# A change to a kernel

A Trainium2 kernel in raw Bass. Each change is traced through the code before it is run; then its result is given, and at the end why.

## The inputs

From the reference program:

~~~python
D_MODEL = 1024
BATCH = 1
SEQ = 1024
DEPTH = 2
N_META = 16
A_HEADS = 8
HEAD_DIM = 64
A_WIDTH = A_HEADS * HEAD_DIM
KV_RANK = 256
IDX_HEADS = 4
IDX_DIM = 64
TOPK_MAX = 256
Q_BLOCK = 128
ROPE_THETA = 500000.0
ROT_DIM = HEAD_DIM // 4
B_HEADS = 8
B_HEAD_DIM = 64
B_WIDTH = B_HEADS * B_HEAD_DIM
DECAY_LORA = 64
AAA_LORA = 64
MV_LORA = 32
GATE_LORA = 160
GN_EPS = 64e-5
FFN_HIDDEN = 4 * D_MODEL
NORM_EPS = 1e-6
A_COLS = A_WIDTH + KV_RANK + IDX_HEADS * IDX_DIM + IDX_DIM + IDX_HEADS
B_COLS = 3 * B_WIDTH + DECAY_LORA + AAA_LORA + GATE_LORA
IN_COLS = A_COLS + B_COLS
kernel_name = "hymba_dsa_rwkv7_hybrid_trunk"
~~~

The reference program's inputs, by name, type and shape:

~~~text
x: float32 [1, 1024, 1024]
meta_tokens: float32 [16, 1024]
norm_mix_pre: float32 [2, 1024]
norm_mix_post: float32 [2, 1024]
norm_ffn_pre: float32 [2, 1024]
norm_ffn_post: float32 [2, 1024]
w_in: float32 [2, 1024, 2916]
mu_shift: float32 [2, 1824]
kv_norm: float32 [2, 256]
w_uk: float32 [2, 256, 64]
w_uv: float32 [2, 256, 64]
idx_k_norm_g: float32 [2, 64]
idx_k_norm_b: float32 [2, 64]
time_w0: float32 [2, 512]
time_w2: float32 [2, 64, 512]
time_a0: float32 [2, 512]
time_a2: float32 [2, 64, 512]
time_g2: float32 [2, 160, 512]
time_k_k: float32 [2, 512]
time_k_a: float32 [2, 512]
time_r_k: float32 [2, 512]
ln_x_w: float32 [2, 512]
ln_x_b: float32 [2, 512]
w_in_vmix: float32 [1, 1024, 32]
mu_vmix: float32 [1, 32]
time_v0: float32 [1, 512]
time_v2: float32 [1, 32, 512]
w_o: float32 [2, 1024, 1024]
w_up: float32 [2, 1024, 4096]
w_down: float32 [2, 4096, 1024]
~~~

## The kernel

This version passes the check below. Parts that the changes do not touch are left out, as marked.

~~~python
from contextlib import ExitStack, contextmanager
import numpy as np
import concourse.bass as bass
from concourse import mybir
F32 = mybir.dt.float32
I32 = mybir.dt.int32
U8 = mybir.dt.uint8
ALU = mybir.AluOpType
ACT = mybir.ActivationFunctionType
P = 128
D = 1024
KT = D // P
SEQ, META = 1024, 16
T = SEQ + META
DEPTH = 2
SLICES, SW = 3, 348
W = SLICES * SW
CH = 64
NCH = -(-T // CH)
ZW = NCH * CH
# ... lines 21 to 34 left out
LEVELS = 6
Z_MISC, Z_KI, Z_QI, Z_C, Z_Q, Z_R, Z_K, Z_V, Z_LORA, Z_XG = 0, 1, 2, 4, 6, 10, 14, 18, 22, 23
NZ = 24
ORDER = [Z_KI, Z_QI, Z_QI + 1, Z_MISC, Z_C, Z_C + 1, *range(Z_Q, NZ)]
PLAIN = (Z_KI, Z_QI, Z_QI + 1, Z_C, Z_C + 1, *range(Z_Q, Z_Q + 4))
FOUND = 27
UNITS = NZ + KT + MT_FFN + KT * (FFN // D)
# ... lines 42 to 47 left out
CONSTS = dict(ident=P, ones=P, blockmean=P, center=P, rot=P, causal=P, ident2=CH, strict=CH, inv0=CH, inv0t=CH,
              levels=(LEVELS - 1) * CH, incl=CH, nincl=CH, reset=ZW, shifts=31, eps=2)
# ... lines 50 to 94 left out
SQ0 = Z0
assert WS0 + 4 * W <= H0
KEY0 = Z0 + Z_C * ZW
VAL0 = Z0 + (Z_C + 1) * ZW
SM0 = U0
PT0 = SM0 + 4 * W
PTW = 2 * (NQB - 1) * P
assert PT0 + 2 * PTW <= Z0 and NQB * P <= PTW
ATT0 = TAIL0 + 2 * P
QX0 = ATT0 + 4 * P
assert QX0 + P <= TAIL0 + 1048
def chunk_buffers():
    spaces = [[X_S0 + 4 * ZW, Z0], [Z0 + Z_KI * ZW, Z0 + (Z_KI + 1) * ZW],
              [Z0 + Z_LORA * ZW, Z0 + (Z_LORA + 1) * ZW], [X_KK0 + 4 * ZW, ARENA],
              [ARENA, ARENA + 2 * W]]
    sizes = dict(kr0=512, kr1=512, bh=256, kh=256, vh=256, vk=512, bm=256, abt=256, akt=256, m=256, mt=256,
                 x=256, off=256, u=256, s=256, ep0=4 * (CH + 1), ep1=4 * (CH + 1), en=256,
                 lb=256, lk=256)
    at = {}
    for name, n in sizes.items():
        space = next(s for s in spaces if s[0] + n <= s[1])
        at[name] = space[0]
        space[0] += n
    return at
CB = chunk_buffers()
def constants():
    c = np.zeros((P, NC_), np.float32)
    def put(name, a):
        c[:, CCOL[name]:CCOL[name] + a.shape[1]] = a
    i = np.arange(P)
    row, col = np.meshgrid(i, i, indexing="ij")
    same = (row // CH) == (col // CH)
    put("ident", (row == col))
    put("ones", np.ones((P, P)))
    put("blockmean", same / HEAD)
    put("center", (row == col) - same / HEAD)
# ... lines 131 to 136 left out
    put("causal", np.where(col <= row, 0.0, MASKED))
    s, t = np.meshgrid(i % CH, np.arange(CH), indexing="ij")
    put("ident2", s == t)
    put("strict", s < t)
    put("inv0", -1.0 * ((t % 2 == 0) & (s == t + 1)))
    put("inv0t", -1.0 * ((s % 2 == 0) & (t == s + 1)))
    lev = [((t >> n) % 2 == 1) & ((s >> n) == (t >> n) - 1) for n in range(1, LEVELS)]
    put("levels", np.concatenate(lev, axis=1))
    j = np.arange(CH)
    incl = ((i % CH)[:, None] <= j[None])
    put("incl", incl)
    put("nincl", -1.0 * incl)
    put("reset", np.broadcast_to(np.arange(ZW) % CH != 0, (P, ZW)))
    put("shifts", np.broadcast_to(np.arange(30, -1, -1, dtype=np.int32), (P, 31)).copy().view(np.float32))
    put("eps", np.broadcast_to(np.array([NORM_EPS, GN_EPS], np.float32), (P, 2)))
# ... lines 152 to 165 left out
class Tally:
    def __init__(self, eng, sems, **credit):
        self.eng, self.sems, self.n, self.i, self.per = eng, sems, dict(credit), None, {}
    def value(self, name, more=0):
        n = self.n[name] + more
        return self.i * self.per.get(name, 0) + n if self.i is not None and self.per.get(name, 0) else n
    def next(self, name, more=1):
        self.n[name] = self.n.get(name, 0) + more
        return self.value(name)
    def skip(self, name, more):
        self.n[name] = self.n.get(name, 0) + more
    @contextmanager
    def loop(self, times, **per):
        start = dict(self.n)
        with self.eng.Fori(0, times) as i:
            self.i, self.per = i, per
            for name in per:
                self.n.setdefault(name, 0)
            yield i
            self.i, self.per = None, {}
        for name, n in self.n.items():
            was = start.get(name, 0)
            assert n - was == per.get(name, 0), (name, n - was, per.get(name, 0))
            self.n[name] = was + times * (n - was)
def trunk(nc, h_in, units, small, params, consts, rope, heads, out):
    with ExitStack() as ctx:
        def sb(name, cols, dt=F32):
            return ctx.enter_context(nc.sbuf_tensor(name, [P, cols], dt))
        arena = sb("arena", ARENA)
# ... lines 195 to 202 left out
        ps = ctx.enter_context(nc.psum_tensor("ps", [P, 8, 512], F32))
# ... lines 204 to 206 left out
        names = (
            "dve_done", "act_done",
# ... lines 209 to 211 left out
            "tile_out", "z_ready",
            "sq_ready", "sq_used", "root_ready", "u_ready", "h_ready", "mix_ready",
# ... lines 214 to 219 left out
            "lora_in", "lora_ready", "lora_out", "kk_in", "kk_sq", "kk_sums", "kk_max", "kk_inv", "kk_ready", "kk_out", "heads_in",
            "rwkv_in", "scan_ready", "exp_ready", "bd_ready", "gram_ready", "turned_ready", "pairs_ready", "km_out", "m_ready", "mt_ready", "x_ready", "x_out",
            "mx_ready", "w_ready", "w_out", "u_mm", "u_out", "s_ready", "s_out", "y_out", "rwkv_done",
            "mean_ready", "gn_sq", "gn_inv", "bonus_in", "bonus_ready", "gate_ready", "gate_out", "spread_ready", "post_used")
        S = {n: ctx.enter_context(nc.semaphore(n)) for n in names}
# ... lines 225 to 237 left out
        def const(name):
            return cst[:, CCOL[name]:CCOL[name] + CONSTS[name]]
# ... lines 240 to 244 left out
        def cb(name, n):
            at = CB[name]
            return arena[:, at:at + n] if at < ARENA else ax("cos", at - ARENA, n)
        def cb4(name, n=CH):
            return cb(name, 4 * n).rearrange("p (g n) -> p g n", g=4)
        def bank4(b, n=P, c0=0):
            return ps[:, b, c0:c0 + 4 * n].rearrange("p (g n) -> p g n", g=4)
        def over4(ap):
            return ap.unsqueeze(1).broadcast_to([P, 4, ap.shape[1]])
        ident = const("ident")
        eps_norm, eps_gn = const("eps")[:, 0:1], const("eps")[:, 1:2]
# ... lines 256 to 349 left out
        def _(sp):
            def source(at):
# ... lines 352 to 355 left out
                first = l * UNITS + NZ + KT
                return first + KT * q + i if i < KT else first + MT_FFN + SQUARES * (i - KT) + q
# ... lines 358 to 367 left out
        def _(pool):
            w = Tally(pool, S)
# ... lines 370 to 375 left out
            for l in range(DEPTH):
# ... lines 377 to 387 left out
                def add_shifted(n):
                    dst = z(ORDER[n])[:, 1:W]
                    pool.wait_ge(S["stage_in"], w.next("stage_in"))
                    nc.gpsimd.tensor_tensor(dst, dst, stage[:, 0:W - 1], ALU.add).then_inc(S["z_ready"], 1)
# ... lines 392 to 401 left out
                def weight_sums(l, q, j):
# ... lines 403 to 409 left out
                    for i, x, y, op in ((1, quarter(b, 0), quarter(b, 1), ALU.add),
                                        (2, w_sum(p, 1), quarter(a, 0), ALU.subtract),
                                        (3, quarter(a, 0), quarter(b, 0), ALU.subtract),
                                        (4, quarter(a, 1), w_sum(p, 2), ALU.subtract)):
# ... lines 414 to 441 left out
                dma(head_room, heads, "heads_in")
# ... lines 443 to 447 left out
                dma(head_room, heads, "heads_in")
# ... lines 449 to 470 left out
        def _(pe):
            w = Tally(pe, S)
            mm = nc.tensor.matmul
            def project(count, rhs, first, group=1, ready=None):
                tiles_in = max(2, RING // group)
                visits = tiles_in * group // RING
                with w.loop(count // tiles_in, tile_out=tiles_in) as i:
                    for j in range(tiles_in):
                        pe.wait_ge(S["tile_out"], w.next("tile_out"))
                        b = SLICES * (j % 2)
                        for g in range(group):
                            u = j * group + g
                            pe.wait_ge(landed[u % RING], i * (16 * visits) + 16 * ((first + u) // RING + 1))
                            for k in range(KT):
                                if ready:
                                    pe.wait_ge(S[ready[0]], ready[1] + ready[2][k])
# ... lines 487 to 492 left out
            def norm_sums(count, sq, b=0):
                for k in range(count):
                    pe.wait_ge(S["sq_ready"], w.next("sq_ready"))
                    for s in range(SLICES):
                        ins = mm(ps[:, b + s, 0:SW], const("ones"), sq[k % 2][:, slice_(s)],
                                 start=(k == 0), stop=(k == count - 1))
                    ins.then_inc(S["sq_used"], 1)
            def one(lhs, src, b, wait, done):
# ... lines 501 to 503 left out
                ins.then_inc(S[done], 1)
            def unit(l, n, extra=()):
                name, first = f"u{n}", l * UNITS + n
                r, b = first % RING, tri_bank(name)
                if tri_out(l, name) > 1:
                    pe.wait_ge(tri(name), tri_out(l, name) - 1)
                pe.wait_ge(landed[r], 16 * (first // RING + 1))
# ... lines 511 to 537 left out
            def seven(l, q, j):
# ... lines 539 to 546 left out
                def product(i, lhs, rhs, sums=0, weights=0, ready=None):
# ... lines 548 to 554 left out
                    for k in range(KT // 2):
                        if ready:
                            pe.wait_ge(S["u_ready"], ready + k)
                        for s in range(2):
                            ins = mm(acc_at(n)[:, s], lhs[:, k * P:(k + 1) * P], rhs(k)[:, s * HALF:(s + 1) * HALF],
                                     start=(k == 0), stop=(k == KT // 2 - 1))
                    ins.then_inc(S["products"], 1)
                for k in (a, b):
                    pe.wait_ge(landed[k], 16 * ((l * UNITS + pos) // RING + 1))
                first = 2 * KT * l + KT + 1 if fresh and q == 0 else None
                product(0, quarter(a, 0), lambda k: upper(k, 0), sums=1 if q else 0, ready=first)
                product(1, quarter(a, 1), lambda k: lower(k, 0), sums=3 if q else 0, ready=first and first + 4)
                product(2, w_sum(p, 2), t_(2), sums=4, weights=2)
                product(3, w_sum(p, 3), lambda k: upper(k, 1), sums=5, weights=3)
                product(4, w_sum(p, 1), t_(1), weights=1)
                product(5, quarter(b, 1), t_(4), sums=6)
                product(6, w_sum(p, 4), lambda k: lower(k, 1), weights=4)
            def pe_chunk(w, odd):
                bh, kh, vh, m, mt, x, off, bm, akt, s_, u_, lb, lk = (
                    cb4(n) for n in ("bh", "kh", "vh", "m", "mt", "x", "off", "bm", "akt", "s", "u", "lb", "lk"))
                kr = cb4("kr%d" % odd, P)
                kap, rt = kr[:, :, 0:CH], kr[:, :, CH:P]
# ... lines 577 to 588 stand in the diff
                    heads(col(6, g, n=P), bh[:, g], kr[:, g])
                    ins = heads(col(1, g), kap[:, g], bh[:, g])
                ins.then_inc(S["gram_ready"], 1)
                for g in range(4):
                    heads(col(2, g), vh[:, g], ident2)
                    heads(col(2, g, 256), kh[:, g], ident2)
                    ins = heads(col(5, g), bh[:, g], ident2)
                ins.then_inc(S["turned_ready"], 1)
                pe.wait_ge(S["y_out"], w.next("y_out"))
                for g in range(4):
# ... lines 599 to 643 stand in the diff
            pe.wait_ge(S["consts_in"], 32)
            for l in range(DEPTH):
                base = l * UNITS
                norm_sums(KT, sq_at)
                unit(l, 0)
                unit(l, 1)
                out_of(l, "u0")
                turn(l, "center", const("center"), z(Z_KI))
                unit(l, 2)
                pe.wait_ge(S["ki_sq"], l + 1)
                turn(l, "kivar", const("blockmean"), ki_sq)
                pe.wait_ge(S["small_in"], 32 * (l + 1))
                turn(l, "rot_qi0", const("rot"), z(Z_QI))
                unit(l, 3)
                turn(l, "rot_qi1", const("rot"), z(Z_QI + 1))
                pe.wait_ge(S["ki_normed"], l + 1)
                turn(l, "rot_ki", const("rot"), z(Z_KI))
# ... lines 661 to 673 left out
                for k in range(2):
                    for s in range(SLICES):
                        ins = mm(ps[:, b + s, 0:SW], const("ones"), zsq[k][:, slice_(s)], start=(k == 0), stop=(k == 1))
# ... lines 677 to 698 left out
                turn(l, "rot_q0", const("rot"), z(Z_Q))
                out_of(l, "u7")
                turn(l, "rot_q1", const("rot"), z(Z_Q + 1))
                unit(l, 10)
                out_of(l, "u8")
                turn(l, "rot_q2", const("rot"), z(Z_Q + 2))
                out_of(l, "u9")
                turn(l, "rot_q3", const("rot"), z(Z_Q + 3))
                unit(l, 11)
                out_of(l, "key")
                turn(l, "rot_key", const("rot"), key)
# ... lines 710 to 714 left out
                for u in range(len(jobs) + 2):
# ... lines 716 to 757 left out
                    if ends(u - 2):
# ... lines 759 to 763 left out
                        for g in range(1 if b == packed else 4):
                            for r in range(2):
                                col = 0 if b == packed else 2 * g + r
                                ins = mm(ps[HEAD * r:HEAD * (r + 1), 4 + turned % 2, g * P:(g + 1) * P],
                                         sums[:, col:col + 1].broadcast_to([P, HEAD]), ident, start=True, stop=True)
# ... lines 769 to 797 left out
                for g in range(4):
                    one(head_spread(g), head_rows, SLICES * (g % 2), "kk_out", "kk_ready")
# ... lines 800 to 803 left out
                for g in range(4):
                    if g >= 2:
                        pe.wait_ge(S["post_used"], used + g - 1)
                    for s in range(SLICES):
                        ins = mm(ps[:, SLICES * (g % 2) + s, 0:SW], const("blockmean"), yv(g)[:, slice_(s)],
# ... lines 809 to 818 left out
                for g in range(4):
# ... lines 820 to 824 left out
                    for s in range(SLICES):
                        ins = mm(ps[:, SLICES * (1 - g % 2) + s, 0:SW], const("blockmean"),
# ... lines 827 to 848 left out
                project(KT, lambda k: tile(X_A0, k, W, ZW) if k < 4 else yv(k - 4), base + NZ,
                        ready=("mix_ready", 5 * l, (1, 1, 1, 1, 2, 3, 4, 5)))
# ... lines 851 to 857 left out
        def _(act):
            w = Tally(act, S)
            go = nc.scalar.activation
            nc.scalar.sem_inc(S["tile_out"], 2)
            nc.scalar.sem_inc(S["pt_out"], 2)
            nc.scalar.sem_inc(S["lora_out"], 2)
            nc.scalar.sem_inc(S["y_out"], 1)
            for name, n in (("tile_out", 2), ("pt_out", 2), ("lora_out", 2)):
                w.skip(name, n)
            def root(n, b=0):
                act.wait_ge(S["sq_used"], w.value("sq_used", 2))
                go(thirds(rstd), banks(b), ACT.Sqrt, bias=eps_norm, scale=1.0 / n).then_inc(S["root_ready"], 1)
            def squares(count, src, sq, n, b=0, ready=False, landed=False):
                for k in range(count):
                    if landed:
                        act.wait_ge(h_landed[k], 16)
                    if ready:
                        act.wait_ge(S["h_ready"], w.next("h_ready"))
                    act.wait_ge(S["sq_used"], w.next("sq_used"))
                    go(sq[k % 2], src(k), ACT.Square).then_inc(S["sq_ready"], 1)
                root(n, b)
            def copies(count, dst, func=ACT.Copy, group=1):
                with w.loop(count // 2, unit_done=2 * group, tile_out=2) as i:
                    for j in range(2):
                        act.wait_ge(S["unit_done"], w.next("unit_done", group))
                        go(thirds(dst(i * 2 + j)), banks(SLICES * j), func).then_inc(S["tile_out"], 1)
                        w.skip("tile_out", 1)
            def plain(l, n):
                name = f"u{n}"
                act.wait_ge(S["unit_done"], l * (NZ + KT) + n + 1)
                go(thirds(z(ORDER[n])), banks(tri_bank(name)), ACT.Copy).then_inc(tri(name), 1)
            def shifted(l, n):
                name, j = f"u{n}", ORDER[n]
                act.wait_ge(S["unit_done"], l * (NZ + KT) + n + 1)
                go(thirds(z(j)), banks(tri_bank(name)), ACT.Copy, scale=omm[:, j:j + 1])
# ... lines 893 to 895 left out
                go(thirds(stage), banks(tri_bank(name)), ACT.Copy, scale=par(l, "mu", j)).then_inc(tri(name), 1)
                act.wait_ge(tri(name), tri_out(l, name))
                act.sem_inc(S["stage_in"], 1)
            def relus(l, js):
                for j in js:
# ... lines 901 to 905 left out
                    go(relu[j % 4][0:rows(b), 0:kn], ps[0:rows(b), 6 + j % 2, 0:kn], ACT.Relu).then_inc(S["relu_ready"], 1)
            def turned_out(l, name, j):
                act.wait_ge(S["virt_done"], virt_at(l, name))
                if j >= 2:
                    act.wait_ge(S["roped"], 5 * l + j - 1)
                go(thirds(rope_tmp[j % 2]), banks(tri_bank(name)), ACT.Copy).then_inc(tri(name), 1)
                act.wait_ge(tri(name), tri_out(l, name))
                act.sem_inc(S["turned"], 1)
            def act_factors(w, i, odd):
                cs = four(X_S0, ZW)[:, :, bass.ds(i * CH, CH)]
                go(cb4("ep%d" % odd, CH + 1)[:, :, 1:], cs, ACT.Exp, scale=-DECAY)
                go(cb4("en", CH), cs, ACT.Exp, scale=DECAY).then_inc(S["exp_ready"], 1)
            def act_chunk(w, i, odd, last=False):
                act.wait_ge(S["turned_ready"], w.next("turned_ready"))
# ... lines 920 to 938 stand in the diff
            for l in range(DEPTH):
                squares(KT, h_at, sq_at, D, ready=l > 0, landed=l == 0)
                if l:
                    act.wait_ge(S["h_stored"], 16 * KT * 2)
                plain(l, 0)
                plain(l, 1)
                act.wait_ge(S["virt_done"], virt_at(l, "center"))
                go(thirds(z(Z_KI)), banks(tri_bank("center")), ACT.Copy)
                go(thirds(ki_sq), banks(tri_bank("center")), ACT.Square).then_inc(tri("center"), 1)
                act.wait_ge(tri("center"), tri_out(l, "center"))
                act.sem_inc(S["ki_sq"], 1)
                plain(l, 2)
                act.wait_ge(S["virt_done"], virt_at(l, "kivar"))
                go(thirds(ki_rstd), banks(tri_bank("kivar")), ACT.Sqrt, bias=eps_norm, scale=1.0).then_inc(tri("kivar"), 1)
# ... lines 953 to 959 left out
                for k in range(2):
                    act.wait_ge(tri(f"u{4 + k}"), tri_out(l, f"u{4 + k}"))
                    go(zsq[k], z(Z_C + k), ACT.Square).then_inc(S["act_done"], 1)
# ... lines 963 to 967 left out
                go(thirds(c_rstd), banks(tri_bank("csq")), ACT.Sqrt, bias=eps_norm, scale=1.0 / KV).then_inc(tri("csq"), 1)
# ... lines 969 to 975 left out
                go(thirds(key), banks(tri_bank("key")), ACT.Copy).then_inc(tri("key"), 1)
                c = tri_bank("val")
                go(val[:, 0:8, :], ps[:, c, :].rearrange("p (b d) -> p b d", d=HEAD), ACT.Copy)
                go(val[0:rows(8), 8, :], ps[0:rows(8), c + 1, 0:HEAD], ACT.Copy).then_inc(tri("val"), 1)
# ... lines 980 to 992 left out
                w.skip("unit_done", NZ)
                turned = 0
                for u in range(len(jobs) + 2):
                    if 1 <= u <= len(jobs):
                        b, g = jobs[u - 1]
                        for r in members(b):
                            for k0, kc in turns(b):
                                act.wait_ge(S["pt_ready"], w.next("pt_ready"))
                                kn = rows(k0 + kc - 1)
                                go(pt(u - 1, r)[0:kn, k0:k0 + kc, :],
                                   ps[0:kn, 4 + turned % 2, 0:kc * P].rearrange("p (k q) -> p k q", q=P),
                                   ACT.Copy).then_inc(S["pt_out"], 1)
                                turned += 1
                    if ends(u - 2):
# ... lines 1007 to 1010 left out
                        go(rinv[:, 0:n], ps[:, 4 + turned % 2, 0:n], ACT.Copy).then_inc(S["pt_out"], 1)
                        turned += 1
                    if u < len(jobs):
                        b, g = jobs[u]
                        for r in members(b):
# ... lines 1016 to 1018 left out
                            go(x, x, ACT.Exp, scale=-1.0, bias=stat[:, at:at + 1],
                               accum_out=stat[:, c:c + 1]).then_inc(S["prob_ready"], 1)
                w.skip("pt_out", turned)
                for g in range(4):
                    act.wait_ge(S["kk_in"], w.next("kk_in"))
                    go(yv(g), tile(X_KK0, g, W, ZW), ACT.Square).then_inc(S["kk_sq"], 1)
                act.wait_ge(S["attn_done"], w.next("attn_done"))
                go(z(Z_LORA)[0:64], z(Z_LORA)[0:64], ACT.Tanh).then_inc(S["act_done"], 1)
                act.wait_ge(S["act_done"], w.next("act_done"))
                go(z(Z_XG), z(Z_XG), ACT.Sigmoid).then_inc(S["act_done"], 1)
                act.wait_ge(S["act_done"], w.next("act_done"))
                go(z(Z_MISC)[0:32], z(Z_MISC)[0:32], ACT.Sigmoid).then_inc(S["act_done"], 1)
                act.wait_ge(S["act_done"], w.next("act_done"))
                act.sem_inc(S["lora_in"], 1)
                outs = [(dst, name, g) for dst, name in ((X_S0, "w0"), (X_A0, "a0"), (X_Y0, "v0"))[:3 if l else 2]
                        for g in range(4)]
                for j, (dst, name, g) in enumerate(outs):
                    if j == 4:
                        act.wait_ge(S["kk_max"], w.next("kk_max"))
                        go(head_rows, head_rows, ACT.Sqrt).then_inc(S["root_ready"], 1)
                    act.wait_ge(S["lora_ready"], w.next("lora_ready"))
                    go(thirds(tile(dst, g, W, ZW)), banks(SLICES * (j % 2)), ACT.Sigmoid,
                       bias=par(l, name, g), scale=1.0).then_inc(S["lora_out"], 1)
# ... lines 1042 to 1048 stand in the diff
                act_chunk(w, NCH - 1, 0, last=True)
                for g in range(4):
                    act.wait_ge(S["post_used"], 12 * l + g + 1)
                    go(tile(X_KK0, g, W, ZW), yv(g), ACT.Square).then_inc(S["gn_sq"], 1)
                act.wait_ge(S["var_ready"], w.next("var_ready"))
                go(thirds(head_rows), ps[0:HEADS, 0:SLICES, 0:SW], ACT.Sqrt, bias=eps_gn[0:HEADS], scale=1.0 / HEAD)\
                    .then_inc(S["root_ready"], 1)
                for g in range(4):
                    act.wait_ge(S["gate_ready"], w.next("gate_ready"))
                    go(thirds(tile(X_KK0, g, W, ZW)), banks(SLICES), ACT.Copy).then_inc(S["gate_out"], 1)
                copies(KT, lambda k: arena[:, bass.ds(k * W + MIX0, W)])
                w.skip("sq_used", 1)
                root(D)
                squares(KT, h_at, sq_at, D, ready=True)
                for p in range(l * PAIRS, (l + 1) * PAIRS):
                    act.wait_ge(S["products"], PRODUCTS * p + 1)
                    if p:
                        act.wait_ge(S["acc_free"], PRODUCTS * (p - 1) + 3)
                    go(halves(first_of), acc_at(PRODUCTS * p), ACT.Copy).then_inc(S["first_out"], 1)
                w.skip("sq_used", 1)
                root(D)
# ... lines 1070 to 1078 stand in the diff
            def normed(l, gain):
                dve.wait_ge(S["root_ready"], w.next("root_ready"))
                do(v.reciprocal(rstd, rstd))
                for k in range(KT):
                    v.scalar_tensor_tensor(tile(U0, k), h_at(k), par(l, gain, k), rstd, ALU.mult, ALU.mult)\
                        .then_inc(S["u_ready"], 1)
                w.skip("u_ready", KT)
                dve.wait_ge(S["u_ready"], w.value("u_ready"))
            def sum_squares(src):
                for k in range(KT):
                    dve.wait_ge(S["tile_out"], w.next("tile_out"))
                    do(v.tensor_tensor(sq_one if k else sq_sum, src(k), src(k), ALU.mult))
                    if k:
                        do(v.tensor_tensor(sq_sum, sq_sum, sq_one, ALU.add))
                dve.sem_inc(S["sq_ready"], 1)
            def add_normed(l, src, gain, res):
# ... lines 1095 to 1097 left out
                for k in range(KT + 1):
                    if k < KT:
                        v.scalar_tensor_tensor(src(k), src(k), par(l, gain, k), rstd, ALU.mult, ALU.mult)\
                            .then_inc(S["dve_done"], 1)
                        scaled.append(w.next("dve_done"))
                    if k == 0:
                        dve.wait_ge(S["h_loaded"], res_loaded)
                    else:
                        dve.wait_ge(S["dve_done"], scaled[k - 1])
                        v.tensor_tensor(h_at(k - 1), res(k - 1), src(k - 1), ALU.add).then_inc(S["h_ready"], 1)
                w.skip("h_ready", KT)
# ... lines 1109 to 1115 left out
            def operand_sums(raw, t, i, k0, k1, last=True):
                b11, b12 = parts(raw, k0, k1, 0), parts(raw, k0, k1, 1)
                b21, b22 = parts(raw, 4 + k0, 4 + k1, 0), parts(raw, 4 + k0, 4 + k1, 1)
                if i == 1:
                    ins = v.tensor_tensor(t_at(t, 1, k0, k1), b12, b11, ALU.subtract)
                elif i == 2:
                    ins = v.tensor_tensor(t_at(t, 2, k0, k1), b22, t_at(t, 1, k0, k1), ALU.subtract)
                elif i == 3:
                    ins = v.tensor_tensor(b12, b22, b12, ALU.subtract)
                else:
                    ins = v.tensor_tensor(t_at(t, 4, k0, k1), b21, t_at(t, 2, k0, k1), ALU.subtract)
# ... lines 1127 to 1129 left out
            def quarters(l, q, j):
# ... lines 1131 to 1135 left out
                first, u = halves(first_of), halves(u_sum)
# ... lines 1137 to 1147 left out
                if not fresh:
                    dve.wait_ge(S["first_out"], p + 1)
                    add(c[0][0], c[0][0], first)
                dve.wait_ge(S["products"], n + 2)
                dve.wait_ge(S["first_out"], p + 1)
                add(c[0][0], first if fresh else c[0][0], m2, 2)
# ... lines 1154 to 1156 left out
                add(c[0][1] if fresh else u, first, m6, 1)
# ... lines 1158 to 1183 left out
            def count_ge(blocks):
                done = []
                for j, b in enumerate(blocks):
                    n, c = rows(b), slice(b - FIRST_SEL, b - FIRST_SEL + 1)
                    if j >= len(junk):
                        dve.wait_ge(S["dve_done"], done[j - len(junk)])
                    v.tensor_scalar(junk[j % 3][0:n, 0:SEL_W[b]], sc(b)[0:n], trial[0:n, c], None,
                                    ALU.is_ge, ALU.add, accum_out=count[0:n, c]).then_inc(S["dve_done"], 1)
                    done.append(w.next("dve_done"))
                dve.wait_ge(S["dve_done"], done[-1])
# ... lines 1194 to 1201 left out
            def bit_step(bit, blocks):
                c = slice(blocks[0] - FIRST_SEL, blocks[-1] - FIRST_SEL + 1)
                shift = const("shifts").bitcast(I32)[:, bass.ds(bit, 1)]
# ... lines 1205 to 1236 left out
                    do(v.scalar_tensor_tensor(eq, pre, left, eq, ALU.is_le, ALU.mult))
                if step == 5:
                    do(v.tensor_tensor(x, x, eq, ALU.add))
                if step == 6:
                    do(v.tensor_scalar(x, x, -NEG, NEG, ALU.mult, ALU.add))
            def dve_operands(w, i, odd):
                at = bass.ds(i * CH, CH)
                ep, en = cb4("ep%d" % odd, CH + 1), cb4("en", CH)
                dve.wait_ge(S["exp_ready"], w.next("exp_ready"))
                kr = cb4("kr%d" % odd, P)
                for dst, src, f in ((kr[:, :, 0:CH], X_KK0, ep[:, :, 0:CH]), (cb4("bh"), X_A0, en),
                                    (cb4("kh"), Z0 + Z_K * ZW, en)):
                    v.tensor_tensor(dst, four(src, ZW)[:, :, at], f, ALU.mult)
# ... lines 1250 to 1305 stand in the diff
            for l in range(DEPTH):
                normed(l, "mix_pre")
                do(v.tensor_scalar(omm, par(l, "mu", 0, NZ), -1.0, 1.0, ALU.mult, ALU.add))
                dve.sem_inc(S["omm_ready"], 1)
                dve.wait_ge(S["small_in"], 32 * (l + 1))
                if l:
                    dve.wait_ge(S["h_stored"], 16 * KT * 2)
                do(v.memset(arena[:, Z0:Z0 + NZ * ZW].rearrange("p (k n) -> p k n", n=ZW)[:, :, W:ZW], 0.0))
                ki = z(Z_KI)
                rope(l, "rot_qi0", z(Z_QI), rope_tmp[0])
                dve.wait_ge(S["ki_root"], l + 1)
                do(v.reciprocal(ki_rstd, ki_rstd))
# ... lines 1318 to 1346 left out
                for b in range(FIRST_SEL, NQB):
                    n = rows(b)
                    d = sc(b)[0:n, b * QB:b * QB + n]
                    do(v.tensor_tensor(d, d, const("causal")[0:n, 0:n], ALU.add))
                first_step()
                with w.loop(FOUND, dve_done=3 + NSEL) as i:
# ... lines 1353 to 1357 left out
                do(v.tensor_copy(mask01[:, P:2 * P], const("causal")))
# ... lines 1359 to 1363 left out
                for u in range(len(jobs) + 3):
                    if u < len(jobs):
# ... lines 1366 to 1377 left out
                        first, blocks, per_job = {0: (0, [2, 3], 1), 1: (0, [2, 3], 1), 2: (2, [4, 5], 2),
                                                  3: (3, [6, 7], 1), 4: (3, [6, 7], 1), 5: (5, [8], 1),
                                                  6: (5, [8], 1)}.get(b, (0, [], 1))
                        for h in (2 * g, 2 * g + 1) if b < packed else ():
                            t = (8 * (b - first) + h) * per_job
# ... lines 1383 to 1399 left out
                    if ends(u - 3):
# ... lines 1401 to 1412 left out
                        else:
                            do(v.tensor_tensor(att_t, bank4(6 + b % 2), rinv.rearrange("p (g q) -> p g q", g=4),
# ... lines 1415 to 1422 left out
                for g in range(4):
# ... lines 1424 to 1426 left out
                    do(v.tensor_tensor_scan(s, const("reset"), s, 0.0, ALU.mult, ALU.add))
                dve.wait_ge(S["att_stored"], 16 * (l + 1) * NQB)
                if l:
                    dve.wait_ge(S["v_in"], w.next("v_in", 64))
                    for g in range(4):
                        do(v.tensor_tensor(vf_at(g), vf_at(g), z(Z_V + g, T), ALU.subtract))
# ... lines 1433 to 1439 left out
                for g in range(4):
                    kk = tile(X_KK0, g, W, ZW)
                    dve.wait_ge(S["kk_ready"], w.next("kk_ready"))
                    v.tensor_tensor(thirds(kk), thirds(kk), banks(SLICES * (g % 2)), ALU.mult).then_inc(S["kk_out"], 1)
                    w.skip("kk_out", 1)
                if l:
                    for g in range(4):
                        do(v.tensor_tensor(vf_at(g), vf_at(g), yv(g, T), ALU.mult))
                        do(v.tensor_tensor(z(Z_V + g, T), z(Z_V + g, T), vf_at(g), ALU.add))
                dve.wait_ge(S["kk_out"], w.value("kk_out"))
                kk4, y4, a4, k4 = four(X_KK0, W), four(X_Y0, W), four(X_A0, W), four(Z0 + Z_K * ZW, W)
                for g in range(4):
                    v.tensor_scalar(yv(g), tile(X_A0, g, W, ZW), par(l, "ka", g), omka[:, g:g + 1],
                                    ALU.mult, ALU.add).then_inc(S["dve_done"], 1)
                    w.next("dve_done")
                dve.wait_ge(S["dve_done"], w.value("dve_done"))
                v.tensor_tensor(k4, k4, y4, ALU.mult).then_inc(S["dve_done"], 1)
                w.next("dve_done")
                do(v.tensor_tensor(a4, a4, kk4, ALU.mult))
                do(v.memset(cb4("s"), 0.0))
                do(v.memset(cb4("ep0", CH + 1)[:, :, 0:1], 1.0))
                do(v.memset(cb4("ep1", CH + 1)[:, :, 0:1], 1.0))
                dve.sem_inc(S["scan_ready"], 1)
                dve.sem_inc(S["rwkv_in"], 1)
# ... lines 1464 to 1477 stand in the diff
                bonus, gate = (lambda g: tile(X_S0, g, W, ZW)), (lambda g: tile(X_KK0, g, W, ZW))
                for g in range(4):
                    if g == 0:
                        v.scalar_tensor_tensor(bonus(0), z(Z_R), par(l, "rk"), z(Z_K), ALU.mult, ALU.mult)\
                            .then_inc(S["bonus_in"], 1)
                    dve.wait_ge(S["mean_ready"], w.next("mean_ready"))
                    v.tensor_tensor(thirds(yv(g)), thirds(yv(g)), banks(SLICES * (g % 2)), ALU.subtract)\
                        .then_inc(S["post_used"], 1)
                for g in range(1, 4):
                    v.scalar_tensor_tensor(bonus(g), z(Z_R + g), par(l, "rk", g), z(Z_K + g), ALU.mult, ALU.mult)\
                        .then_inc(S["bonus_in"], 1)
                for g in range(4):
# ... lines 1490 to 1498 left out
                w.skip("post_used", 8)
# ... lines 1500 to 1542 left out
def kernel(**inputs):
# ... lines 1544 to 1550 left out
    def blocks(w):
        k, m = w.shape
        return w.reshape(k // D, KT, P, m // P, P).transpose(3, 0, 2, 1, 4).reshape(-1, P, D)
    def columns(l):
# ... lines 1555 to 1557 left out
        vm = f["w_in_vmix"][l - 1] if l else zeros(D, 32)
        z = _np.concatenate([xg[:, 128:], vm, wi_, zeros(D, 60), ki, ki, qi, c, q, r, k, v, xw, xa, xg[:, :128]],
# ... lines 1560 to 1584 left out
    arrays = {
        "h_in": h, "units": units, "small": _np.stack([small(l) for l in range(DEPTH)]),
        "params": _np.concatenate([params(l) for l in range(DEPTH)], axis=1), "consts": consts, "rope": rope,
        "heads": head_selectors()}
    arrays = {k: _np.ascontiguousarray(v) for k, v in arrays.items()}
    nc = _bacc.Bacc("TRN2", target_bir_lowering=False, num_devices=1)
    args = [nc.dram_tensor(k, a.shape, _mybir.dt.from_np(a.dtype), kind="ExternalInput").ap() for k, a in arrays.items()]
# ... lines 1592 to 1596 left out
~~~

## The check

Each version is built for the chip and then run in the instruction-level simulator with its race detector on. The run must end, and the outputs must be finite and agree with the reference within bounds. A version can fail by a data race, a semaphore race, a deadlock, NaN or inf, wrong values, a read of memory that it has not written, or a refusal by the build. The simulator fills memory that was never written with NaN and refuses most reads of bytes that still belong to an earlier tile. The race detector takes semaphore waits and drains, with what follows from them, as order. Queue order serves between TensorE's matmuls and transposes, except in the row-tile case below; on another engine it does not order a compute instruction's write after an earlier compute instruction's read, whatever the distance. It also counts as data races, when nothing orders them, two engines on one PSUM bank and 32-partition quadrant, reads included; two matmuls from different row tiles of one tiling mode into one bank and quadrant; and two Pool instructions in which different Q7 cores both read or both write the same 16 partitions, the cores being counted from each operand's start partition. A wait on an engine's compute instruction covers its earlier compute instructions. Most reads of SBUF or PSUM bytes last written under another tensor's name are refused, padding included.

## Change 1, to the kernel above

~~~diff
--- before.py
+++ after.py
@@ -577,12 +577,10 @@
                 vm, km = cb("vk", 512)[:, 0:256].rearrange("p (g n) -> p g n", g=4), \
                     cb("vk", 512)[:, 256:512].rearrange("p (g n) -> p g n", g=4)
                 ident2 = const("ident2")
-                pairs = lambda half: (2 * half, 2 * half + 1)
                 def heads(out, lhs, rhs, start=True, stop=True):
                     for r in (0, HEAD):
                         ins = mm(out[r:r + HEAD], lhs[r:r + HEAD], rhs[r:r + HEAD], start=start, stop=stop)
                     return ins
-                half_bank = lambda b0, b1, g: ps[:, b1 if g > 1 else b0, (g % 2) * CH:(g % 2 + 1) * CH]
                 col = lambda b, g, c0=0, n=CH: ps[:, b, c0 + g * n:c0 + (g + 1) * n]
                 pe.wait_ge(S["bd_ready"], w.next("bd_ready"))
                 for g in range(4):
@@ -599,45 +597,42 @@
                     ins = heads(col(3, g, n=P), kh[:, g], kr[:, g])
                 ins.then_inc(S["pairs_ready"], 1)
                 for n in range(1, LEVELS):
-                    for half in range(2):
-                        pe.wait_ge(S["m_ready"], w.next("m_ready"))
-                        for g in pairs(half):
-                            ins = heads(half_bank(0, 1, g), off[:, g], m[:, g])
-                        ins.then_inc(S["x_ready"], 1)
+                    pe.wait_ge(S["m_ready"], w.next("m_ready"))
+                    for g in range(4):
+                        ins = heads(col(0, g), off[:, g], m[:, g])
+                    ins.then_inc(S["x_ready"], 1)
                     if n == 1:
-                        pe.wait_ge(S["s_out"], w.next("s_out", 2))
-                    for half in range(2):
-                        pe.wait_ge(S["x_out"], w.next("x_out"))
-                        pe.wait_ge(S["mt_ready"], w.next("mt_ready"))
-                        if n < LEVELS - 1:
-                            for g in pairs(half):
-                                ins = heads(half_bank(4, 7, g), mt[:, g], x[:, g])
-                            ins.then_inc(S["mx_ready"], 1)
-                        for g in pairs(half):
-                            ins = heads(half_bank(2, 5, g), x[:, g], mt[:, g])
+                        pe.wait_ge(S["s_out"], w.next("s_out"))
+                    pe.wait_ge(S["x_out"], w.next("x_out"))
+                    pe.wait_ge(S["mt_ready"], w.next("mt_ready"))
+                    if n < LEVELS - 1:
+                        for g in range(4):
+                            ins = heads(col(4, g), mt[:, g], x[:, g])
                         ins.then_inc(S["mx_ready"], 1)
+                    for g in range(4):
+                        ins = heads(col(7, g), x[:, g], mt[:, g])
+                    ins.then_inc(S["mx_ready"], 1)
                 pe.wait_ge(S["km_out"], w.next("km_out"))
-                for half in range(2):
-                    for g in pairs(half):
-                        heads(half_bank(0, 1, g), kap[:, g], s_[:, g], start=True, stop=False)
-                        ins = heads(half_bank(0, 1, g), akt[:, g], vm[:, g], start=False, stop=True)
-                    ins.then_inc(S["w_ready"], 1)
-                for half in range(2):
-                    pe.wait_ge(S["mt_ready"], w.next("mt_ready"))
-                    pe.wait_ge(S["w_out"], w.next("w_out"))
-                    for g in pairs(half):
-                        ins = heads(half_bank(2, 5, g), mt[:, g], x[:, g])
-                    ins.then_inc(S["u_mm"], 1)
-                for half in range(2):
-                    pe.wait_ge(S["u_out"], w.next("u_out"))
-                    for g in pairs(half):
-                        heads(half_bank(4, 7, g), km[:, g], vm[:, g], start=True, stop=False)
-                        heads(half_bank(4, 7, g), bm[:, g], u_[:, g], start=False, stop=True)
-                        y = col(3, g)
-                        heads(y, s_[:, g], rt[:, g], start=True, stop=False)
-                        heads(y, vm[:, g], lk[:, g], start=False, stop=False)
-                        ins = heads(y, u_[:, g], lb[:, g], start=False, stop=True)
-                    ins.then_inc(S["s_ready"], 1)
+                for g in range(4):
+                    heads(col(0, g), kap[:, g], s_[:, g], start=True, stop=False)
+                    ins = heads(col(0, g), akt[:, g], vm[:, g], start=False, stop=True)
+                ins.then_inc(S["w_ready"], 1)
+                pe.wait_ge(S["mt_ready"], w.next("mt_ready"))
+                pe.wait_ge(S["w_out"], w.next("w_out"))
+                for g in range(4):
+                    ins = heads(col(2, g), mt[:, g], x[:, g])
+                ins.then_inc(S["u_mm"], 1)
+                pe.wait_ge(S["u_out"], w.next("u_out"))
+                for g in range(4):
+                    heads(col(4, g), km[:, g], vm[:, g], start=True, stop=False)
+                    ins = heads(col(4, g), bm[:, g], u_[:, g], start=False, stop=True)
+                ins.then_inc(S["s_ready"], 1)
+                for g in range(4):
+                    y = col(3, g)
+                    heads(y, s_[:, g], rt[:, g], start=True, stop=False)
+                    heads(y, vm[:, g], lk[:, g], start=False, stop=False)
+                    ins = heads(y, u_[:, g], lb[:, g], start=False, stop=True)
+                ins.then_inc(S["s_ready"], 1)
             def pe_chunks(w):
                 for c in range(NCH):
                     pe_chunk(w, c % 2)
@@ -920,19 +915,15 @@
                 go(cb("vk", 512), ps[:, 2, :], ACT.Copy)
                 go(cb("bm", 256), ps[:, 5, 0:256], ACT.Copy, scale=-1.0).then_inc(S["km_out"], 1)
                 for n in range(1, LEVELS):
-                    for half in range(2):
-                        act.wait_ge(S["x_ready"], w.next("x_ready"))
-                        go(cb("x", 256)[:, P * half:P * (half + 1)], ps[:, half, 0:P],
-                           ACT.Copy).then_inc(S["x_out"], 1)
+                    act.wait_ge(S["x_ready"], w.next("x_ready"))
+                    go(cb("x", 256), ps[:, 0, 0:256], ACT.Copy).then_inc(S["x_out"], 1)
                     if n == 1:
-                        act.wait_ge(S["s_out"], w.next("s_out", 2))
+                        act.wait_ge(S["s_out"], w.next("s_out"))
                         if not last:
                             act_factors(w, i + 1, 1 - odd)
-                for ready, dst, b, done in (("w_ready", "x", (0, 1), "w_out"), ("u_mm", "u", (2, 5), "u_out")):
-                    for half in range(2):
-                        act.wait_ge(S[ready], w.next(ready))
-                        go(cb(dst, 256)[:, P * half:P * (half + 1)], ps[:, b[half], 0:P],
-                           ACT.Copy).then_inc(S[done], 1)
+                for ready, dst, b, done in (("w_ready", "x", 0, "w_out"), ("u_mm", "u", 2, "u_out")):
+                    act.wait_ge(S[ready], w.next(ready))
+                    go(cb(dst, 256), ps[:, b, 0:256], ACT.Copy).then_inc(S[done], 1)
                 act.wait_ge(S["s_ready"], w.next("s_ready", 2))
                 go(four(X_Y0, ZW)[:, :, bass.ds(i * CH, CH)], bank4(3, CH), ACT.Copy).then_inc(S["y_out"], 1)
             act.wait_ge(S["consts_in"], 32)
@@ -1042,7 +1033,7 @@
                     w.skip("lora_out", 1)
                 act.wait_ge(S["scan_ready"], w.next("scan_ready"))
                 act_factors(w, 0, 0)
-                with w.loop(NCH // 2, s_out=4, turned_ready=2, x_ready=4 * (LEVELS - 1), w_ready=4, u_mm=4,
+                with w.loop(NCH // 2, s_out=2, turned_ready=2, x_ready=2 * (LEVELS - 1), w_ready=2, u_mm=2,
                             s_ready=4) as i:
                     act_chunk(w, i * 2, 0)
                     act_chunk(w, i * 2 + 1, 1)
@@ -1070,9 +1061,9 @@
         @block.vector
         def _(dve):
             v = nc.vector
-            for name, n in (("sq_used", 2), ("kk_out", 2), ("s_out", 2)):
+            for name, n in (("sq_used", 2), ("kk_out", 2), ("s_out", 1)):
                 nc.vector.sem_inc(S[name], n)
-            w = Tally(dve, S, tile_out=2, s_out=2, y_out=1, kk_out=2)
+            w = Tally(dve, S, tile_out=2, s_out=1, y_out=1, kk_out=2)
             def do(ins):
                 ins.then_inc(S["dve_done"], 1)
                 dve.wait_ge(S["dve_done"], w.next("dve_done"))
@@ -1250,56 +1241,43 @@
                 v.tensor_copy(cb4("vh"), four(Z0 + Z_V * ZW, ZW)[:, :, at])
                 v.tensor_tensor(kr[:, :, CH:P], four(Z0 + Z_R * ZW, ZW)[:, :, at], ep[:, :, 1:],
                                 ALU.mult).then_inc(S["bd_ready"], 1)
-            def over2(ap):
-                return ap.unsqueeze(1).broadcast_to([P, 2, ap.shape[1]])
-            def new_state(w, odd, half):
-                s_ = cb4("s")[:, 2 * half:2 * half + 2]
+            def new_state(w, odd):
+                s_ = cb4("s")
                 dve.wait_ge(S["s_ready"], w.next("s_ready"))
-                do(v.tensor_tensor(s_, s_, bank4(7 if half else 4, CH)[:, 0:2], ALU.add))
-                decay = cb4("ep%d" % odd, CH + 1)[:, 2 * half:2 * half + 2, CH:CH + 1].broadcast_to([P, 2, CH])
+                do(v.tensor_tensor(s_, s_, bank4(4, CH), ALU.add))
+                dve.wait_ge(S["s_ready"], w.next("s_ready"))
+                decay = cb4("ep%d" % odd, CH + 1)[:, :, CH:CH + 1].broadcast_to([P, 4, CH])
                 v.tensor_tensor(s_, s_, decay, ALU.mult).then_inc(S["s_out"], 1)
                 dve.wait_ge(S["s_out"], w.next("s_out"))
             def dve_chunk(w, i, odd, first=False, last=False):
-                half2 = lambda name, half: cb4(name)[:, 2 * half:2 * half + 2]
-                bank2 = lambda b0, b1, half: bank4(b1 if half else b0, CH)[:, 0:2]
-                level = [over2(const("levels")[:, j * CH:(j + 1) * CH]) for j in range(LEVELS - 1)]
+                level = [over4(const("levels")[:, j * CH:(j + 1) * CH]) for j in range(LEVELS - 1)]
                 ident2 = const("ident2")
+                m, mt, off, abt = (cb4(n) for n in ("m", "mt", "off", "abt"))
+                dve.wait_ge(S["gram_ready"], w.next("gram_ready"))
+                v.tensor_tensor(abt, bank4(6, P)[:, :, 0:CH], over4(const("strict")), ALU.mult).then_inc(S["dve_done"], 1)
+                abt_done = w.next("dve_done")
+                v.tensor_tensor(m, bank4(1, CH), over4(const("inv0")), ALU.mult).then_inc(S["dve_done"], 1)
+                m_done = w.next("dve_done")
+                dve.wait_ge(S["dve_done"], abt_done)
+                v.tensor_tensor(off, abt, level[0], ALU.mult)
+                dve.wait_ge(S["dve_done"], m_done)
+                v.tensor_tensor(m, m, over4(ident2), ALU.add).then_inc(S["m_ready"], 1)
+                do(v.tensor_tensor(mt, abt, over4(const("inv0t")), ALU.mult))
+                v.tensor_tensor(mt, mt, over4(ident2), ALU.add).then_inc(S["mt_ready"], 1)
                 if not first:
-                    new_state(w, 1 - odd, 0)
-                dve.wait_ge(S["gram_ready"], w.next("gram_ready"))
-                for half in range(2):
-                    m, mt, off, abt = (half2(n, half) for n in ("m", "mt", "off", "abt"))
-                    if half == 0:
-                        v.tensor_tensor(cb4("abt"), bank4(6, P)[:, :, 0:CH], over4(const("strict")), ALU.mult)\
-                            .then_inc(S["dve_done"], 1)
-                        abt_done = w.next("dve_done")
-                    v.tensor_tensor(m, bank4(1, CH)[:, 2 * half:2 * half + 2], over2(const("inv0")), ALU.mult)\
-                        .then_inc(S["dve_done"], 1)
-                    m_done = w.next("dve_done")
-                    dve.wait_ge(S["dve_done"], abt_done)
-                    v.tensor_tensor(off, abt, level[0], ALU.mult)
-                    dve.wait_ge(S["dve_done"], m_done)
-                    v.tensor_tensor(m, m, over2(ident2), ALU.add).then_inc(S["m_ready"], 1)
-                    do(v.tensor_tensor(mt, abt, over2(const("inv0t")), ALU.mult))
-                    v.tensor_tensor(mt, mt, over2(ident2), ALU.add).then_inc(S["mt_ready"], 1)
-                if not first:
-                    new_state(w, 1 - odd, 1)
+                    new_state(w, 1 - odd)
                 for n in range(1, LEVELS):
-                    for half in range(2):
-                        m, mt, off, abt = (half2(k, half) for k in ("m", "mt", "off", "abt"))
-                        if n < LEVELS - 1:
-                            dve.wait_ge(S["mx_ready"], w.next("mx_ready"))
-                            v.tensor_tensor(off, abt, level[n], ALU.mult)
-                            v.tensor_tensor(m, m, bank2(4, 7, half), ALU.subtract).then_inc(S["m_ready"], 1)
+                    if n < LEVELS - 1:
                         dve.wait_ge(S["mx_ready"], w.next("mx_ready"))
-                        v.tensor_tensor(mt, mt, bank2(2, 5, half), ALU.subtract).then_inc(S["mt_ready"], 1)
-                        if n == 1:
-                            if half == 0:
-                                dve.wait_ge(S["pairs_ready"], w.next("pairs_ready"))
-                                v.tensor_tensor(cb4("akt"), bank4(3, P)[:, :, 0:CH], over4(const("strict")), ALU.mult)
-                            else:
-                                v.tensor_tensor(cb4("lb"), bank4(6, P)[:, :, CH:P], over4(const("nincl")), ALU.mult)
-                                v.tensor_tensor(cb4("lk"), bank4(3, P)[:, :, CH:P], over4(const("incl")), ALU.mult)
+                        v.tensor_tensor(off, abt, level[n], ALU.mult)
+                        v.tensor_tensor(m, m, bank4(4, CH), ALU.subtract).then_inc(S["m_ready"], 1)
+                    dve.wait_ge(S["mx_ready"], w.next("mx_ready"))
+                    v.tensor_tensor(mt, mt, bank4(7, CH), ALU.subtract).then_inc(S["mt_ready"], 1)
+                    if n == 1:
+                        dve.wait_ge(S["pairs_ready"], w.next("pairs_ready"))
+                        v.tensor_tensor(cb4("akt"), bank4(3, P)[:, :, 0:CH], over4(const("strict")), ALU.mult)
+                        v.tensor_tensor(cb4("lb"), bank4(6, P)[:, :, CH:P], over4(const("nincl")), ALU.mult)
+                        v.tensor_tensor(cb4("lk"), bank4(3, P)[:, :, CH:P], over4(const("incl")), ALU.mult)
                 if not last:
                     dve_operands(w, i + 1, 1 - odd)
             dve.wait_ge(S["consts_in"], 32)
@@ -1464,14 +1442,13 @@
                 dve_operands(w, 0, 0)
                 assert NCH % 2
                 dve_chunk(w, 0, 0, first=True)
-                with w.loop((NCH - 3) // 2, exp_ready=2, gram_ready=2, pairs_ready=2, mx_ready=2 * (4 * LEVELS - 6),
-                            s_ready=4, s_out=4, dve_done=2 * 7) as i:
+                with w.loop((NCH - 3) // 2, exp_ready=2, gram_ready=2, pairs_ready=2, mx_ready=2 * (2 * LEVELS - 3),
+                            s_ready=4, s_out=2, dve_done=2 * 4) as i:
                     dve_chunk(w, i * 2 + 1, 1)
                     dve_chunk(w, i * 2 + 2, 0)
                 dve_chunk(w, NCH - 2, 1)
                 dve_chunk(w, NCH - 1, 0, last=True)
-                new_state(w, 0, 0)
-                new_state(w, 0, 1)
+                new_state(w, 0)
                 w.skip("y_out", NCH)
                 dve.wait_ge(S["y_out"], w.value("y_out"))
                 dve.sem_inc(S["rwkv_done"], 1)
~~~

### Trace

1. The diff in order.
   - PE `pe_chunk`: `pairs` and `half_bank` go. The level products use bank 0 (x), bank 4 (m·x) and bank 7 (mt). `s_out` is taken once, not twice. w is in bank 0, u in bank 2, the state in bank 4, y in bank 3. `s_ready` comes once after the state and once after y.
   - ACT `act_chunk`: whole copies of 256 columns from banks 0 and 2, and one `s_out` per chunk.
   - ACT loop: the per-trip counts are changed.
   - DVE start: the `s_out` credit is 1.
   - DVE `new_state` and `dve_chunk`: four groups at a time. `new_state` has two `s_ready` waits, one on each side of its add, and now stands after the gram work.
   - DVE driver: the loop counts change, with one `new_state(w, 0)` at the end.

2. Counts. T = 1040, so NCH = 17 and LEVELS = 6.
   - m_ready: DVE gives 1 + 4 = 5 per chunk, and PE waits n = 1..5, so 5.
   - mt_ready: DVE gives 1 + 5 = 6; PE waits 5 in the levels and 1 before u.
   - mx_ready: PE gives 4·2 + 1 = 9; DVE waits 9, and 2·(2·6−3) = 18 per trip of two chunks.
   - x_ready: 5 per chunk, 10 per ACT trip, as `2 * (LEVELS - 1)` says.
   - w_ready and u_mm: 1 per chunk. s_ready: 2 per chunk, 4 per trip on ACT and on DVE.
   - dve_done: abt, m, the `do` of mt, and the `do` of s make 4 per chunk, 8 per trip.
   - The DVE runs chunk 0, then seven trips (1 to 14), then 15 and 16. ACT runs eight trips (0 to 15), then 16. All the `Tally.loop` asserts hold.

3. s_out. Does the smaller credit leave a waiter short? The credit makes 1. PE and ACT chunk 0 wait for 1, chunk 1 for 2, chunk 16 for 17. The DVE reaches 2 in chunk 1 and 17 in chunk 16, and the final `new_state` gives 18. In layer 1, chunk 0 waits for 18. The counts close, with no deadlock: `new_state` for chunk i waits on `s_ready` of chunk i, which PE issues before gram i+1.

4. Bank 4. PE writes m·x, DVE subtracts it and raises m_ready, which PE takes at the next level before writing bank 4 again. The last m read is at n = 4, and the n = 5 m_ready comes before the state matmuls. The next chunk's first write follows `pe.wait_ge(S["s_out"], ...)`, raised after the DVE add that read bank 4. Ordered.

5. Bank 7 and mt. The DVE read ends in mt_ready, taken before the next level's write and once more before u. DVE writes mt only after the second mx_ready of a level, after both PE readers. In the next chunk mt is rewritten after gram_ready, and the Trainium skill's TensorE page says matmuls complete in program order, so the u matmuls that read mt are covered.

6. Banks 0, 2 and 3. Bank 0 is rewritten only after x_out or w_out. Bank 2 holds vk until km_out, and then u, which is read before u_out. Bank 3 holds the pairs; DVE reads them for akt and lk at n = 1, and the later mt_ready increments cover those reads before y is written. The next pairs wait for y_out. No bank has two engines at once on these lines.

7. Accumulation. Could one start=True clear an open group? In bank 0, each g has its start and its stop together before g+1. Bank 4 and bank 3 are the same. The r = 0 and r = 64 halves write different quadrants, which the PSUM page of the Trainium skill keeps independent. This closes, and the row tiles stay in separate quadrants as well.

8. DVE-only hazards. off reads abt after the abt_done wait, and m is updated after m_done. At the levels, the reread of m and mt comes after an mx_ready that PE raised after its m_ready and mt_ready waits. akt, lb and lk are overwritten after gram_ready, past the previous chunk's readers. ACT rewrites ep(1−odd) only after s_out, past the decay read. These close.

9. The tile s. PE now runs the four groups of `heads(col(4, g), bm...)`, raises s_ready once, and only then runs `heads(y, s_[:, g], rt[:, g], start=True, stop=False)`, which reads s; the second s_ready follows. DVE waits for the first and does `do(v.tensor_tensor(s_, s_, bank4(4, CH), ALU.add))`, which writes s. The second wait comes after this add. Is the write ordered after PE's reads of s?

10. Chunks 1 to 16. `new_state` for chunk i−1 stands after `dve.wait_ge(S["gram_ready"], ...)` of chunk i. PE issues gram i after all y matmuls of i−1, and a wait on an instruction covers the earlier ones. So for the 16 calls inside `dve_chunk` the add is ordered.

11. The last call, `new_state(w, 0)` after `dve_chunk(w, NCH - 1, 0, last=True)`. No gram follows. The last DVE wait before it is the n = 5 mx_ready of chunk 16. In layer 0 its first wait is s_ready ≥ 33, met by the last bank-4 matmul of chunk 16. The 12 `heads` calls of y, four of which read s, are issued after that. The add on s waits only for 33; value 34, which would cover y, is awaited after the add. Could another semaphore order it? y_out and rwkv_done come later on the DVE side, and PE waits for nothing between the state and y. The write and the reads have no edge between them.

12. Weighing. Counts, banks and operands hold, and the ACT side is ordered. The unordered pair is the DVE write of s against the PE reads in y of chunk 16, present in both layers on every schedule because no wait connects them. The race detector should report it. Wrong values would be only a possible further effect, since y could use an updated state. The forecast is a data race on s at the tail of the first layer's scan.

Verdict before the run: it fails with a data race (chance of passing: 4 in 100).

### Result

The version failed with a data race.

~~~text
RaceCondition: Single-core race (core 0)
WRITE(arena) without proper synchronization with prior op READ(arena) which is PE instruction #5322, but this WRITE is only synchronized with PE instructions through #5321.
Prior Instruction I-7557 :  PE Matmult out=[dt.float32@ps_set+1536:[[4096, 64], [1, 64]]] in=[dt.float32@arena_set+4416:[[41760, 64], [1, 64]], dt.float32@arena_set+9952:[[41760, 64], [1, 64]]] start_tensor_calc=True stop_tensor_calc=False tile_size=(64, 64) tile_position=(0, 0) 
Current Instruction I-22194 : DVE TensorTensor wait:S[s_ready]>=33 out=[dt.float32@arena_set+9952:[[41760, 128], [1, 256]]] in=[dt.float32@arena_set+9952:[[41760, 128], [1, 256]], dt.float32@ps_set+2048:[[4096, 128], [1, 256]]] op=AluOpType.add  update:S[dve_done]++1
~~~

## Trying a fix

Steps 9 and 11 found it: the DVE add on s at arena+9952 waits for `s_ready` 33 (2·16 + 1), which covers PE through #5321, while #5322 reads s into bank 3 for y. The add needs count 34, taken before it in `new_state`.

~~~diff
--- before.py
+++ after.py
@@ -1244,7 +1244,6 @@
             def new_state(w, odd):
                 s_ = cb4("s")
-                dve.wait_ge(S["s_ready"], w.next("s_ready"))
+                dve.wait_ge(S["s_ready"], w.next("s_ready", 2))
                 do(v.tensor_tensor(s_, s_, bank4(4, CH), ALU.add))
-                dve.wait_ge(S["s_ready"], w.next("s_ready"))
                 decay = cb4("ep%d" % odd, CH + 1)[:, :, CH:CH + 1].broadcast_to([P, 4, CH])
                 v.tensor_tensor(s_, s_, decay, ALU.mult).then_inc(S["s_out"], 1)
~~~

The single wait now takes both increments of a chunk, so the add follows every y matmul, the last chunk's included. The tally still grows by 2 per call and 4 per trip. PE waits for nothing between the two increments, so no deadlock arises. What remains is a second fault that the first one hid, perhaps at the handover to the next layer; the bank and buffer orders retraced show none. Chance of passing: 93 in 100.

The patched version passed the check.

The pass confirms the order that the add on s lacked, and that the counts close in both layers. It does not show how a chip behaves, as the patched version was not run on one. The patch cures the fault. It gives up the overlap of the last call's add with y; the first `s_ready` now releases nothing alone. A second buffer for s would keep that overlap.

## Why change 1 failed

The deciding rule, in the check and in the message, is that a wait on an engine's compute instruction covers, of that engine's compute instructions, only that one and the earlier ones. Before the change each half raised `s_ready` only after its own y matmuls, so the wait in front of each half's add also covered PE's reads of that half of s.

The Trainium skill's architecture page calls unsynchronised concurrent access to the same memory a real hazard, so a chip could compute y from a changed state; that was not run.

The trace in hindsight. The forecast before the run was right, by the real cause. Steps 9 to 11 decided it.

Step 5 is false in "only after the second mx_ready of a level": the n = 5 level raises just one, by `if n < LEVELS - 1`. The order still holds, since that one follows the sole product there that reads mt.

The patched version leaves the banks, the increments and the totals of steps 2 to 7 as they were, so its pass supports those steps, for the simulator only. The race in layer 1 that step 12 names was never reported by itself, as the failing run stopped in layer 0; the patched run met no race in either layer.

To carry over. When a completion increment is moved ahead of further readers of a buffer that its waiter updates in place, check each call of the waiter, above all the final one after the loop, where the next iteration's waits no longer protect it.
